# Two-layer trunk with recurrent, spatial-gating and forget-attention mixers and convolutional feed-forward blocks

A Trainium2 kernel in Tile, and a series of changes to it. Each change is traced through the code, then its result is given.

The kernel runs `mix0`, `ffn0`, `mix1` and `ffn1` over 1024 tokens of width 1024, with normalised activations held as the high and low parts `AH` and `AL`. `Weights` streams weight blocks by DMA and splits them into `wh` and `wl`, and each projection accumulates three products per block in PSUM. In `mix1`, `weave` alternates two generators: `chain` traces attention head by head, while `fill` traces `sgu` and the next pair's `qkv`, with `pace` turning a chain position into a number of filler steps. Pools `pl` and `pl2` hold tiles of `mix1`, and the DRAM tiles `cdr` and `ydr` carry the forget-gate sums and the mixer outputs. Dependencies recorded as the code is traced order the engines, and a tile takes its slot at its first write, once the slot's earlier tile has been released by all its accessors.

## The inputs

The reference program's inputs, by name, type and shape:

~~~text
x: float32 [1, 1024, 1024]
mix0_norm: float32 [1, 1024]
mix0_w_in: float32 [1, 1024, 2560]
lru_conv_w: float32 [1, 4, 512]
lru_conv_b: float32 [1, 512]
lru_wa: float32 [1, 8, 64, 64]
lru_ba: float32 [1, 512]
lru_wx: float32 [1, 8, 64, 64]
lru_bx: float32 [1, 512]
lru_lambda: float32 [1, 512]
sconv_w: float32 [1, 3, 512]
sconv_b: float32 [1, 512]
mix0_w_out: float32 [1, 1024, 1024]
mix1_norm: float32 [1, 1024]
mix1_w_in: float32 [1, 1024, 2568]
sgu_norm: float32 [1, 512]
sgu_w: float32 [1, 8, 128, 128]
sgu_b: float32 [1, 8, 128]
fox_bf: float32 [1, 8]
mix1_w_out: float32 [1, 1024, 1024]
ffn_norm: float32 [2, 1024]
ffn_up: float32 [2, 1024, 5632]
ffn_conv_w: float32 [2, 3, 5632]
ffn_conv_b: float32 [2, 5632]
ffn_down: float32 [2, 2816, 1024]
final_norm: float32 [1024]
~~~

## The kernel

This version passes the check below. Parts that the changes do not touch are left out, as marked.

~~~python
from contextlib import ExitStack
import concourse.bass as bass
import concourse.tile as tile
from concourse import mybir
from concourse.masks import make_identity
from concourse._compat import with_exitstack
F32 = mybir.dt.float32
F32R = mybir.dt.float32r
AF = mybir.ActivationFunctionType
ALU = mybir.AluOpType
AX = mybir.AxisListType
PSUM = bass.MemoryType.PSUM
DRAM = bass.MemoryType.DRAM
P = 128
T = 1024
H = 512
D = 1024
DC = 8
NH = 8
HD = 64
DFF = 2816
NF = DFF // P
EPS = 1e-6
LRU_C = 8.0
GROUPS = [3] * 6 + [4]
HALF = (slice(0, H), slice(H, T))
START = [(a[0], int(a[1])) for a in "r0 r1 s0 r2 s1 p0 r3 s2 p1 s3 p2 w0 p3".split()]
A_STEPS = ((), (0,), (1,), (2,), (3,), (4,), (5,), (6, 7))
def run(*gens):
    for g in gens:
        for _ in g:
            pass
def weave(main, fill, pace):
    done = 0
    for pos in main:
        want = pace(pos)
        while done < want and fill is not None:
            if next(fill, "end") == "end":
                fill = None
            done += 1
    if fill is not None:
        run(fill)
class Weights:
    def __init__(self, nc, pool, plan):
        self.nc, self.pool, self.plan = nc, pool, plan
        self.raw, self.ready = [], []
        self.n_dma = self.n_conv = self.n_get = 0
    def _dma(self):
        while self.n_dma < min(self.n_conv + 3, len(self.plan)):
            key, ap = self.plan[self.n_dma]
            k, m = ap.shape[1], ap.shape[2]
            w = self.pool.tile([P, DC, P], F32, tag="wst", bufs=3, name=f"wst{self.n_dma}")
            self.nc.sync.dma_start(w[:, :k, :m], ap)
            self.raw.append((w, k, m))
            self.n_dma += 1
    def ahead(self, depth=3, eng=None):
        self._dma()
        while self.n_conv < min(self.n_get + depth, len(self.plan)):
            w, k, m = self.raw[self.n_conv]
            wh = self.pool.tile([P, DC, P], F32R, tag="wh", bufs=3, name=f"wh{self.n_conv}")
            wl = self.pool.tile([P, DC, P], F32R, tag="wl", bufs=3, name=f"wl{self.n_conv}")
            self.nc.scalar.copy(wh[:, :k, :m], w[:, :k, :m])
            (eng or self.nc.vector).tensor_tensor(
                wl[:, :k, :m], w[:, :k, :m], wh[:, :k, :m].bitcast(F32), op=ALU.subtract)
            self.ready.append((wh, wl))
            self.n_conv += 1
            self._dma()
    def get(self, key):
        assert self.plan[self.n_get][0] == key, (self.plan[self.n_get][0], key)
        self.ahead()
        r = self.ready[self.n_get]
        self.n_get += 1
        return r
@with_exitstack
def trunk(ctx: ExitStack, tc: tile.TileContext, x, mix0_norm, mix0_w_in, lru_conv_w, lru_conv_b,
# ... lines 76 to 78 left out
    nc = tc.nc
    pe, act, dve, pool = nc.tensor, nc.scalar, nc.vector, nc.gpsimd
    x = x[0]
    out = out[0]
    def win(w, c0):
        return w[0, :, c0:c0 + P].rearrange("(k p) m -> p k m", p=P)
    plan = []
    if "mix0" in stages:
        for c in range(4):
            for nm, off in (("xa", 0), ("ga", 512), ("cp", 1024), ("vb", 2048), ("bp", 1536)):
                plan.append((f"0{nm}{c}", win(mix0_w_in, off + c * P)))
        for h in range(2):
            for oc in range(DC):
                plan.append((f"0o{h}{oc}", win(mix0_w_out, oc * P)))
    def plan_ffn(ly):
        def up(f):
            for nm, off in (("g", 0), ("v", DFF)):
                c0 = off + f * P
                plan.append((f"{ly}{nm}{f}",
                             ffn_up[ly, :, c0:c0 + P].rearrange("(k p) m -> p k m", p=P)))
        def dn(h, f0, n):
            for oc in range(DC):
                plan.append((f"{ly}d{h}{f0}{oc}",
                             ffn_down[ly, f0 * P:(f0 + n) * P, oc * P:(oc + 1) * P]
                             .rearrange("(k p) m -> p k m", p=P)))
        f0 = 0
        up(0)
        for n in GROUPS:
            for f in range(f0 + 1, f0 + n):
                up(f)
            if f0 + n < NF:
                up(f0 + n)
                dn("x", f0, n)
            elif f"ffn{ly}" == stages[-1]:
                for f in range(f0, NF - 1):
                    plan.append((f"{ly}t{f}", ffn_down[ly, f * P:(f + 1) * P, :]
                                 .rearrange("p (k m) -> p k m", m=P)))
            else:
                dn("0", f0, n)
                dn("1", f0, n)
# ... lines 119 to 121 left out
    if "mix1" in stages:
        def p_sgu(c):
            plan.append((f"1g{c}", win(mix1_w_in, 512 + c * P)))
            plan.append((f"1u{c}", win(mix1_w_in, c * P)))
        def p_qkv(c):
            for i, nm in enumerate("qkv"):
                plan.append((f"1{nm}{c}", win(mix1_w_in, 1024 + 512 * i + c * P)))
        p_qkv(0)
        for c in range(4):
# ... lines 131 to 133 left out
        for h in range(2):
            for oc in range(DC):
                plan.append((f"1o{h}{oc}", win(mix1_w_out, oc * P)))
    if "ffn1" in stages:
        plan_ffn(1)
    cp = ctx.enter_context(tc.tile_pool(name="const", bufs=1))
    wpool = ctx.enter_context(tc.tile_pool(name="wp", bufs=1))
    tmp = ctx.enter_context(tc.tile_pool(name="tmp", bufs=1))
    big = ctx.enter_context(tc.tile_pool(name="big", bufs=2, space=PSUM))
    dram = ctx.enter_context(tc.tile_pool(name="dr", bufs=1, space=DRAM))
    W = Weights(nc, wpool, plan)
    def t4(name):
        return tmp.tile([P, T], F32, tag="t4", bufs=4, name=name)
    def t2(name):
        return tmp.tile([P, H], F32, tag="t2", bufs=4, name=name)
    def pbig(name):
        return big.tile([P, T], F32, tag="big", name=name)
    sml = {}
    def open_sml(name):
        sml["cm"] = tc.tile_pool(name=f"sml{name}", bufs=4, space=PSUM)
        sml["p"] = sml["cm"].__enter__()
    def close_sml():
        sml["cm"].__exit__(None, None, None)
    open_sml("a")
    def psml(name):
        return sml["p"].tile([P, H], F32, tag="sml", name=name)
    eps = cp.tile([P, 1], F32, name="eps")
    dve.memset(eps, EPS)
    junk = cp.tile([P, 1], F32, name="junk")
    act.activation(junk, eps, AF.Abs_reciprocal_sqrt)
    ident = cp.tile([P, P], F32, name="ident")
    make_identity(nc, ident)
    ones = cp.tile([P, P], F32, name="ones")
    pool.memset(ones, 1.0 / D)
    def load_rows(name, groups):
        n = sum(r for _, r in groups)
        raw = tmp.tile([P, P], F32, tag="praw", bufs=2, name=f"raw_{name}")
        at, offs = 0, []
        for ap, r in groups:
            nc.sync.dma_start(raw[at:at + r, :], ap)
            offs.append(at)
            at += r
        t = cp.tile([P, n], F32, name=f"par_{name}")
        return t, offs, raw, n
    def turn_rows(t, offs, raw, n):
        ps = psml("pt")
        pe.transpose(ps[:, :n], raw[:n, :], ident[:n, :n])
        dve.tensor_copy(t, ps[:, :n])
        return t
    def r1(ap):
        return ap.rearrange("a (c p) -> (a c) p", p=P)
    AH = cp.tile([P, DC, T], F32R, name="AH")
    AL = cp.tile([P, DC, T], F32R, name="AL")
    st = {"hT": None, "pool": None}
    def open_h(name):
        st["pool"] = tc.tile_pool(name=f"h_{name}", bufs=1, side="right")
        p = st["pool"].__enter__()
        st["hT"] = p.tile([P, DC, T], F32, name=f"hT_{name}")
    def close_h():
        st["pool"].__exit__(None, None, None)
        st["hT"] = None
    hdr = dram.tile([P, DC, T], F32, name="hdr")
    class Norm:
        def __init__(self, half, gcol, name):
            self.h, self.gcol, self.name = half, gcol, f"{name}{half}"
            self.hT = st["hT"]
            self.ss = None
        def sq(self, c):
            s = HALF[self.h]
            t = self.ss = (t2(f"ss_{self.name}") if c == 0 else self.ss)
            if c == 0:
                act.activation(t, self.hT[:, c, s], AF.Square)
            else:
                q = t2(f"sq_{self.name}{c}")
                act.activation(q, self.hT[:, c, s], AF.Square)
                dve.tensor_tensor(t, t, q, op=ALU.add)
        def rstd(self):
            ps = psml(f"ms_{self.name}")
            pe.matmul(ps, ones, self.ss, start=True, stop=True)
            r0, q = t2(f"r0_{self.name}"), t2(f"q_{self.name}")
            act.activation(r0, ps, AF.Abs_reciprocal_sqrt, bias=eps)
            dve.scalar_tensor_tensor(q, ps, EPS, r0, op0=ALU.add, op1=ALU.mult)
            dve.scalar_tensor_tensor(q, q, -0.5, r0, op0=ALU.mult, op1=ALU.mult)
            dve.scalar_tensor_tensor(r0, q, 1.5, r0, op0=ALU.add, op1=ALU.mult)
            self.r = r0
        def chunk(self, c):
            s = HALF[self.h]
            y = t2(f"y_{self.name}{c}")
            dve.scalar_tensor_tensor(y, self.hT[:, c, s], self.gcol(c), self.r,
                                     op0=ALU.mult, op1=ALU.mult)
            split(AH[:, c, s], AL[:, c, s], y, pool if c % 2 else dve)
        def rest(self):
            self.rstd()
            for c in range(DC):
                self.chunk(c)
    def rsqrt_set():
        act.activation(junk, eps, AF.Abs_reciprocal_sqrt)
    def split(h, l, src, eng=None):
        act.copy(h, src)
        (eng or dve).tensor_tensor(l, src, h.bitcast(F32), op=ALU.subtract)
    def proj_half(ps, w, s, hook=None):
        wh, wl = w
        for k in range(DC):
            for i, (a, b) in enumerate(((wh, AH), (wh, AL), (wl, AH))):
                pe.matmul(ps, a[:, k], b[:, k, s], start=(k == 0 and i == 0),
                          stop=(k == DC - 1 and i == 2))
            if k == 3 and hook is not None:
                hook()
    def proj(key):
        w = W.get(key)
        ps = pbig(key)
        for s in HALF:
            proj_half(ps[:, s], w, s)
        return ps
    def proj_two(k1, k2, hook=None, between=None):
        w1, w2 = W.get(k1), W.get(k2)
        p1, p2 = pbig(k1), pbig(k2)
        for h, s in enumerate(HALF):
            for p_, w in ((p1, w1), (p2, w2)):
                proj_half(p_[:, s], w, s, hook)
                hook = None
            if h == 0 and between is not None:
                between()
        return p1, p2
    def conv(dst, src, taps, bias):
        n = len(taps)
        act.activation(dst, src, AF.Identity, scale=taps[n - 1], bias=bias)
        for j in range(n - 2, -1, -1):
            dl = n - 1 - j
            dve.scalar_tensor_tensor(dst[:, dl:], src[:, :T - dl], taps[j], dst[:, dl:],
                                     op0=ALU.mult, op1=ALU.add)
    def cols(t, off, n=1):
        return lambda c: t[:, off + c:off + c + 1]
    order = [s for s in ("mix0", "ffn0", "mix1", "ffn1") if s in stages] + ["fin"]
    sp_cm = tc.tile_pool(name="start", bufs=1)
    spl = sp_cm.__enter__()
    g0 = spl.tile([P, D], F32, name="g0")
    xs_, last = [], {}
    class Start:
        def __init__(self, half):
            self.h = half
            self.ss = spl.tile([P, 4, 4], F32, name=f"sss{half}")
        def load(self, tt):
            xt = spl.tile([P, D], F32, tag="x", bufs=5, name=f"x{tt}")
            nc.sync.dma_start(xt, x[tt * P:(tt + 1) * P, :])
            xs_.append(xt)
        def root(self, tt):
            y = t4(f"xn{tt}")
            sm = self.ss[:, tt % 4]
            v, r, q = sm[:, 1:2], sm[:, 2:3], sm[:, 3:4]
            act.activation(y, xs_[tt], AF.Square, accum_out=sm[:, 0:1])
            dve.tensor_scalar(v, sm[:, 0:1], 1.0 / D, EPS, op0=ALU.mult, op1=ALU.add)
            act.activation(r, v, AF.Abs_reciprocal_sqrt)
            dve.tensor_tensor(q, v, r, op=ALU.mult)
            dve.scalar_tensor_tensor(q, q, -0.5, r, op0=ALU.mult, op1=ALU.mult)
            dve.scalar_tensor_tensor(r, q, 1.5, r, op0=ALU.add, op1=ALU.mult)
            return y, r
        def scale(self, tt, y, r):
            dve.scalar_tensor_tensor(y, xs_[tt], r, g0, op0=ALU.mult, op1=ALU.mult)
        def put(self, tt, y):
            for q_ in range(2):
                ps = psml(f"xp{tt}{q_}")
                for i in range(4):
                    c = 4 * q_ + i
                    pe.transpose(ps[:, i * P:(i + 1) * P], y[:, c * P:(c + 1) * P], ident)
                src = ps.rearrange("p (i t) -> p i t", i=4)
                dst = slice(4 * q_, 4 * q_ + 4), slice(tt * P, (tt + 1) * P)
                last["act"] = act.copy(AH[:, dst[0], dst[1]], src)
                last["dve"] = dve.tensor_tensor(
                    AL[:, dst[0], dst[1]], src, AH[:, dst[0], dst[1]].bitcast(F32),
                    op=ALU.subtract)
# ... lines 305 to 346 left out
        def residual(oc):
            if ly:
                return
            xc = t4(f"xc{oc}").rearrange("p (n c) -> p n c", n=DC)
            nc.sync.dma_start(xc, x[:, oc * P:(oc + 1) * P].rearrange("(n p) c -> p n c", p=P))
            for h in range(2):
                ps = psml(f"xr{oc}{h}")
                for i in range(4):
                    pe.transpose(ps[:, i * P:(i + 1) * P], xc[:, 4 * h + i], ident)
                act.copy(hT[:, oc, HALF[h]], ps)
# ... lines 357 to 386 left out
    def load_cw(ly):
        w = [ffn_conv_w[ly, k].rearrange("(c p) -> c p", p=P) for k in range(3)]
        b = ffn_conv_b[ly].rearrange("(c p) -> c p", p=P)
        rows = (load_rows(f"c{ly}0", [(w[0], 44), (w[1], 44)]),
                load_rows(f"c{ly}1", [(w[2], 44), (b, 44)]))
        def turn():
            cw[ly] = [turn_rows(*r) for r in rows]
        return turn
    def ffn(ly, norms):
# ... lines 396 to 400 left out
        fp = tc.tile_pool(name=f"ffn{ly}", bufs=1)
        pl = fp.__enter__()
        def up_tail(f, pg, pv):
            g = t4(f"cg{ly}{f}")
            conv(g, pg, [t(f) for t in taps], bias(f))
            act.activation(g, g, AF.Silu)
            v = t4(f"cv{ly}{f}")
            conv(v, pv, [t(NF + f) for t in taps], bias(NF + f))
            dve.tensor_tensor(v, v, g, op=ALU.mult)
            ah = pl.tile([P, T], F32R, tag="ah", bufs=nbuf, name=f"ah{ly}{f}")
            al = pl.tile([P, T], F32R, tag="al", bufs=nbuf, name=f"al{ly}{f}")
            split(ah, al, v)
            return ah, al
        def up(f):
            if f == 0:
                pg, pv = proj_two(f"{ly}g{f}", f"{ly}v{f}", norms[1].rest)
            else:
                pg = proj(f"{ly}g{f}")
                pv = proj(f"{ly}v{f}")
            return up_tail(f, pg, pv)
        def down(h, tag, f0, a, oc):
            wh, wl = W.get(f"{ly}d{tag}{f0}{oc}")
            s = HALF[h]
            ps = psml(f"dp{ly}{f0}{h}{oc}")
            n = len(a)
            for k in range(n):
                ah, al = a[k]
                for i, (p_, q_) in enumerate(((wh, ah), (wh, al), (wl, ah))):
                    pe.matmul(ps, p_[:, k], q_[:, s], start=(k == 0 and i == 0),
                              stop=(k == n - 1 and i == 2))
            dve.tensor_tensor(hT[:, oc, s], ps, hT[:, oc, s], op=ALU.add)
        def down_both(f0, a, oc):
            wh, wl = W.get(f"{ly}dx{f0}{oc}")
            n = len(a)
            for h in range(2):
                s = HALF[h]
                ps = psml(f"dp{ly}{f0}{h}{oc}")
                for k in range(n):
                    ah, al = a[k]
                    for i, (p_, q_) in enumerate(((wh, ah), (wh, al), (wl, ah))):
                        pe.matmul(ps, p_[:, k], q_[:, s], start=(k == 0 and i == 0),
                                  stop=(k == n - 1 and i == 2))
                dve.tensor_tensor(hT[:, oc, s], ps, hT[:, oc, s], op=ALU.add)
        def finish(f0, a):
# ... lines 445 to 451 left out
            gf = pl.tile([P, D], F32, name="gf")
            nc.sync.dma_start(gf, final_norm.rearrange("(a d) -> a d", a=1).partition_broadcast(P))
            rsqrt_set()
            def residual(tt):
                r = t4(f"res{tt}")
                for q in range(2):
                    ps = psml(f"rt{tt}{q}")
                    for i in range(4):
                        pe.transpose(ps[:, i * P:(i + 1) * P],
                                     hT[:, 4 * q + i, tt * P:(tt + 1) * P], ident)
                    act.copy(r[:, HALF[q]], ps)
                return r
            def part(ps, tt, k0, k1):
                ts_ = slice(tt * P, (tt + 1) * P)
                for s in HALF:
                    for k in range(k0, k1):
                        (ah, al), (wh, wl) = a[k], ws[k]
                        for i, (p_, q_) in enumerate(((ah, wh), (al, wh), (ah, wl))):
                            pe.matmul(ps[:, s], p_[:, ts_], q_[:, s], start=(k == 0 and i == 0),
                                      stop=(k == n - 1 and i == 2), skip_group_check=True)
            def out_tile(tt, ps, r):
                o_ = t4(f"o{tt}")
                sm = pl.tile([P, 4], F32, tag="fsm", bufs=3, name=f"fsm{tt}")
# ... lines 475 to 501 left out
        for n in GROUPS:
            for f in range(f0 + 1, f0 + n):
                acts.append(up(f))
            if f0 + n < NF:
                nxt_act = up(f0 + n)
                for oc in range(DC):
                    down_both(f0, acts, oc)
                acts = [nxt_act]
            elif after == "fin":
                finish(f0, acts)
            else:
                new = [Norm(0, gcols[after], f"nf{ly}"), Norm(1, gcols[after], f"nf{ly}")]
                rsqrt_set()
                for h in range(2):
                    for oc in range(DC):
                        down(h, str(h), f0, acts, oc)
                        if after.startswith("mix"):
                            nc.sync.dma_start(hdr[:, oc, HALF[h]], hT[:, oc, HALF[h]])
                        if h == 1 and oc == 0:
                            new[0].rstd()
                        new[h].sq(oc)
                        for c in A_STEPS[oc] if h else ():
                            new[0].chunk(c)
            f0 += n
        fp.__exit__(None, None, None)
        return new
    def mix0(norms):
        pxa, pga = proj_two("0xa0", "0ga0", between=norms[1].rest)
        yp = tc.tile_pool(name="y0", bufs=1)
        ypl = yp.__enter__()
        Y = ypl.tile([P, DC, T], F32, name="Y0")
        lp = tc.tile_pool(name="l0", bufs=1)
        pl = lp.__enter__()
        small = pl.tile([P, 40], F32, name="lsm")
        lam = par[:, o_lam:o_lam + 4]
        al_, th, e, s_, s2, acc, sp4 = (small[:, 4 * i:4 * i + 4] for i in range(7))
        act.activation(al_, lam, AF.Abs)
        act.activation(th, al_, AF.Tanh, scale=1.0 / 32)
        dve.tensor_scalar(e, th, 1.0, None, op0=ALU.add)
        dve.reciprocal(e, e)
# ... lines 542 to 558 left out
        for nm, wsrc in (("a", lru_wa), ("x", lru_wx)):
            raw = t2(f"gw{nm}").rearrange("p (c m) -> p c m", c=4)
            pool.memset(raw, 0.0)
            v = wsrc[0].rearrange("(c e) i j -> e i c j", e=2)
            for e_ in range(2):
                r = slice(64 * e_, 64 * e_ + 64)
                pool.dma_start(raw[r, :, r], v[e_])
            h_ = pl.tile([P, 4, P], F32R, name=f"gwh{nm}")
            l_ = pl.tile([P, 4, P], F32R, name=f"gwl{nm}")
            with tc.issue_after(last["act"].ins), tc.issue_after(last["dve"].ins):
                split(h_, l_, raw)
            gw.append((h_, l_))
        def lt(name, bufs=1, dt=F32):
            return pl.tile([P, T], dt, tag=name[:-1], bufs=bufs, name=name)
        def gate(name, w, c, xh, xl):
            out_ = []
            for hh, s in enumerate(HALF):
                ps = psml(f"{name}{hh}")
                for i, (a, b) in enumerate(((w[0], xh), (w[0], xl), (w[1], xh))):
                    pe.matmul(ps, a[:, c], b[:, s], start=i == 0, stop=i == 2)
                out_.append((ps, s))
            return out_
        lw = [cols(par, o_lw + 4 * j) for j in range(4)]
        sw = [cols(par, o_sw + 4 * j) for j in range(3)]
        lb, sb = cols(par, o_lb), cols(par, o_sb)
        ba, bx = cols(par, o_ba), cols(par, o_bx)
        def y_put(c, h):
            split(AH[:, c, HALF[h]], AL[:, c, HALF[h]], Y[:, c, HALF[h]])
        for c in range(4):
# ... lines 588 to 595 left out
            gg = lt(f"gg{c}")
            act.activation(gg, pga, AF.Gelu_apprx_tanh)
            pcp = proj(f"0cp{c}")
            cpr = t4(f"cpr{c}")
# ... lines 600 to 603 left out
            for ps, s in pra:
                act.activation(r[:, s], ps, AF.Sigmoid, bias=ba(c))
            for ps, s in pix:
                act.activation(ig[:, s], ps, AF.Sigmoid, bias=bx(c))
            act.activation(r, r, AF.Tanh, scale=sp4[:, c:c + 1])
            w = lt(f"w{c}")
            dve.tensor_scalar(w, r, 1.0, None, op0=ALU.add)
# ... lines 611 to 623 left out
            if c == 3:
                for c_ in range(DC - 1):
                    y_put(c_, 0)
                for s in HALF:
                    dve.tensor_tensor(Y[:, 7, s], pbp[:, s], sc[:, s], op=ALU.mult)
                    if s is HALF[0]:
                        y_put(7, 0)
            else:
                dve.tensor_tensor(Y[:, 4 + c, :], pbp, sc, op=ALU.mult)
        lp.__exit__(None, None, None)
# ... lines 634 to 636 left out
    def mix1(norms):
        norms[1].rest()
        close_h()
        lp = tc.tile_pool(name="l1", bufs=1)
        pl = lp.__enter__()
        lp2 = tc.tile_pool(name="l1b", bufs=1)
        pl2 = lp2.__enter__()
        pfill = psml
        def half(key, w, s):
            ps = pfill(key)
            wh, wl = w
            for k in range(DC):
                for i, (a, b) in enumerate(((wh, AH), (wh, AL), (wl, AH))):
                    pe.matmul(ps, a[:, k], b[:, k, s], start=(k == 0 and i == 0),
                              stop=(k == DC - 1 and i == 2))
                yield ps
        fraw = pl2.tile([P, DC, NH], F32, name="fraw")
        pool.dma_start(fraw, mix1_w_in[0, :, 2560:2568].rearrange("(k p) m -> p k m", p=P))
        fst = pl2.tile([P, DC, 16], F32R, name="fst")
        split(fst[:, :, 0:8], fst[:, :, 8:16], fraw)
        bf = pl2.tile([8, 1], F32, name="bf")
        pool.dma_start(bf, fox_bf.rearrange("a h -> h a"))
        sel = pl2.tile([16, 8], F32, name="sel")
        dve.tensor_tensor(sel, ident[0:16, 0:8], ident[0:16, 8:16], op=ALU.add)
        cdr = dram.tile([NH, T], F32, name="cdr")
        ydr = dram.tile([P, DC, T], F32, name="ydr")
        lx, on8, cr = t4("lx"), t4("on8"), t4("cr")
        pool.memset(on8[:8], 1.0)
        f_rows = []
        def f_half(hh):
            s = HALF[hh]
            pf = pfill(f"f{hh}")
            for k in range(DC):
                for i, b in enumerate((AH, AL)):
                    pe.matmul(pf[0:16], fst[:, k], b[:, k, s], start=(k == 0 and i == 0),
                              stop=(k == DC - 1 and i == 1))
            rows = t2(f"frow{hh}")
            act.copy(rows[0:16], pf[0:16])
            f_rows.append(rows)
        def f_logit(hh):
            s, rows = HALF[hh], f_rows[hh]
            pg = psml(f"fl{hh}")
            pe.matmul(pg[0:8], sel, rows[0:16], start=True, stop=True)
            dve.tensor_scalar(lx[0:8, s], pg[0:8], bf, None, op0=ALU.add)
        def f_end():
            act.activation(cr[0:8], lx[0:8], AF.Abs)
            act.activation(cr[0:8], cr[0:8], AF.Sigmoid)
            act.activation(cr[0:8], cr[0:8], AF.Ln)
            dve.scalar_tensor_tensor(lx[0:8], lx[0:8], 0.0, cr[0:8], op0=ALU.min, op1=ALU.add)
            dve.tensor_tensor_scan(cr[0:8], on8[0:8], lx[0:8], 0.0, op0=ALU.mult, op1=ALU.add)
            nc.sync.dma_start(cdr, cr[0:8])
        stk, cbs = {}, {}
        def load_c(h_):
            cbs[h_] = (pl if h_ % 2 else pl2).tile([P, T], F32, tag="cb", name=f"cb{h_}")
            nc.sync.dma_start(cbs[h_], cdr[h_:h_ + 1, :].partition_broadcast(P))
        def qkv(pr, first=False):
            e, o_ = 2 * pr, 2 * pr + 1
            late = pr % 2
            for h_ in (e, o_):
                p_, n_ = (pl, 1) if late and h_ == o_ else (pl2, 2)
                stk[h_] = [p_.tile([P, T], F32R, tag=t, bufs=n_, name=f"{t}{h_}")
                           for t in ("qs", "kh")]
                stk[h_].append(p_.tile([P, DC, P], F32R, tag="vv", bufs=n_, name=f"vv{h_}"))
            kl = (pl if late else pl2).tile([P, T], F32R, tag="kl", bufs=1, name=f"kl{pr}")
            stk[e].append(kl[0:64])
            stk[o_].append(kl[64:128])
            lo, hi = slice(0, 64), slice(64, 128)
            def tail_q(ps, s):
                for h_, r, nr in ((e, lo, hi), (o_, hi, lo)):
                    q = stk[h_][0]
                    act.activation(q[r, s], ps[r], AF.Copy, scale=-(HD ** -0.5))
                    dve.scalar_tensor_tensor(q[nr, s], ps[r], -(HD ** -0.5), q[r, s].bitcast(F32),
                                             op0=ALU.mult, op1=ALU.subtract)
            def tail_k(ps, s):
                for h_, r, nr in ((e, lo, hi), (o_, hi, lo)):
                    k_ = stk[h_][1]
                    act.copy(k_[r, s], ps[r])
                    dve.tensor_tensor(kl[r, s], ps[r], k_[r, s].bitcast(F32), op=ALU.subtract)
                    pool.tensor_copy(k_[nr, s], k_[r, s].bitcast(F32))
            def tail_v(ps, s, hh):
                v = t2(f"v{pr}{hh}")
                act.copy(v, ps)
                pt = pfill(f"vt{pr}{hh}")
                for i in range(4):
                    pe.transpose(pt[:, i * P:(i + 1) * P], v[:, i * P:(i + 1) * P], ident)
                pv = pt.rearrange("p (n c) -> p n c", n=4)
                for h_, r in ((e, lo), (o_, hi)):
                    vv = stk[h_][2][:, 4 * hh:4 * hh + 4]
                    act.copy(vv[:, :, lo], pv[:, :, r])
                    dve.tensor_tensor(vv[:, :, hi], pv[:, :, r], vv[:, :, lo].bitcast(F32),
                                      op=ALU.subtract)
            def one(nm, w, hh):
                s = HALF[hh]
                for ps in half(f"1{nm}{pr}{hh}", w, s):
                    yield
                {"q": tail_q, "k": tail_k}[nm](ps, s) if nm != "v" else tail_v(ps, s, hh)
                yield
            if first:
                ws = [W.get(f"1{nm}{pr}") for nm in "qkv"]
                for hh in range(2):
                    for nm, w in zip("qkv", ws):
                        yield from one(nm, w, hh)
                        if hh and nm == "q":
                            f_half(0)
                            f_half(1)
                        elif hh and nm == "k":
                            f_logit(0)
                            f_logit(1)
                            f_end()
            else:
                for nm in "qkv":
                    w = W.get(f"1{nm}{pr}")
                    for hh in range(2):
                        yield from one(nm, w, hh)
        def attn(h_):
            qs, kh, vv, kl = stk[h_]
            cb = cbs[h_]
            r0 = 64 * (h_ % 2)
            qr = qs[r0:r0 + 64]
            pts = {}
            def soft(j):
                n = (j + 1) * P
                q_ = slice(j * P, n)
                S = pbig(f"S{h_}{j}")
                for a in range(0, n, H):
                    b = min(a + H, n)
                    pe.matmul(S[:, a:b], qs[:, q_], kh[:, a:b], start=True, stop=False)
                    pe.matmul(S[:, a:b], qr[:, q_], kl[:, a:b], start=False, stop=True)
                cm = pl.tile([P, P], F32, tag="cm", bufs=2, name=f"cm{h_}{j}")
                pool.affine_select(cm, cb[:, q_], [[-1, P]], ALU.is_ge, 1e30, base=0,
                                   channel_multiplier=1)
                sm = pl.tile([P, 4], F32, tag="sm", bufs=4, name=f"sm{h_}{j}")
                Pt = t4(f"P{h_}{j}")
                if j:
                    dve.tensor_tensor_reduce(Pt[:, :j * P], cb[:, :j * P], S[:, :j * P], 1.0, 3e38,
                                             ALU.add, ALU.min, sm[:, 0:1])
                dve.tensor_tensor_reduce(Pt[:, q_], cm, S[:, q_], 1.0, sm[:, 0:1] if j else 3e38,
                                         ALU.add, ALU.min, sm[:, 1:2])
                act.activation(Pt[:, :n], Pt[:, :n], AF.Exp, bias=sm[:, 1:2], scale=-1.0,
                               accum_out=sm[:, 2:3])
                dve.reciprocal(sm[:, 3:4], sm[:, 2:3])
                dve.tensor_scalar(Pt[:, :n], Pt[:, :n], sm[:, 3:4], None, op0=ALU.mult)
                pts[j] = Pt
            def pv(g):
# ... lines 781 to 783 left out
                def mm(m, th, tl):
                    for i in range(2):
                        kb = 2 * m + i
                        c0 = P if kb == 2 * g + 1 else 0
                        w_ = 256 - c0
                        for z, t in enumerate((th, tl)):
                            pe.matmul(acc[:, c0:256], vv[:, kb], t[:, 256 * i:256 * i + w_],
                                      start=(kb == 0 and z == 0),
                                      stop=(kb == 2 * g + 1 and z == 1), skip_group_check=True)
                for m in range(g + 1):
                    pt = psml(f"pt{h_}{g}{m}")
                    a = 0
                    for i in range(2):
                        kb = 2 * m + i
                        for src in ((j1,) if kb == 2 * g + 1 else (j0, j1)):
                            pe.transpose(pt[:, a:a + P], src[:, kb * P:(kb + 1) * P], ident)
                            a += P
                    th = pl.tile([P, H], F32R, tag="th", bufs=2, name=f"th{h_}{g}{m}")
                    tl = pl.tile([P, H], F32R, tag="tl", bufs=2, name=f"tl{h_}{g}{m}")
                    act.copy(th[:, :a], pt[:, :a])
                    dve.tensor_tensor(tl[:, :a], pt[:, :a], th[:, :a].bitcast(F32),
                                      op=ALU.subtract)
                    if todo is not None:
                        mm(*todo)
                    todo = (m, th, tl)
                    yield
                mm(*todo)
                yt = pl.tile([64, 256], F32, tag="yt", bufs=3, name=f"yt{h_}{g}")
                act.copy(yt, acc[64:128, :256])
                dve.tensor_tensor(yt, acc[0:64, :256], yt, op=ALU.add)
                nc.sync.dma_start(ydr[r0:r0 + 64, 4 + h_ // 2, 256 * g:256 * g + 256], yt)
            return soft, pv
        def chain(heads):
            fs = None
            for h_ in heads:
                soft, pv = attn(h_)
                soft(0)
                yield h_ + 0.02
                soft(1)
                if h_ + 1 < NH:
                    load_c(h_ + 1)
                yield h_ + 0.04
                if fs is not None:
                    yield from at(fs[1](3), h_ + 0.05, 0.05)
                for g in range(3):
                    soft(2 * g + 2)
                    yield h_ + 0.2 + 0.25 * g
                    soft(2 * g + 3)
                    yield h_ + 0.25 + 0.25 * g
                    yield from at(pv(g), h_ + 0.25 + 0.25 * g, 0.1)
                fs = soft, pv
            yield from at(fs[1](3), heads[-1] + 0.9, 0.1)
        def at(gen, pos, span):
            for i, _ in enumerate(gen):
                yield pos + span * (i + 1) / 5
        def sgu(c):
            raw = t2(f"sw{c}")[:, :256].rearrange("p (e s) -> p e s", e=2)
            nc.sync.dma_start(raw, sgu_w[0, 2 * c:2 * c + 2].rearrange("e t s -> t e s"))
            gain = pl2.tile([P, P], F32, tag="gain", name=f"gain{c}")
            nc.sync.dma_start(gain, sgu_norm[0:1, c * P:(c + 1) * P].partition_broadcast(P))
            pool.affine_select(raw, raw, [[0, 2], [-1, P]], ALU.is_ge, 0.0, base=0,
                               channel_multiplier=1)
            wth = pl2.tile([P, 2, P], F32R, tag="wth", name=f"wth{c}")
            wtl = pl2.tile([P, 2, P], F32R, tag="wtl", name=f"wtl{c}")
            pw = pfill(f"pw{c}")
            for e in range(2):
                pe.transpose(pw[:, e * P:(e + 1) * P], raw[:, e], ident)
            pw_ = pw[:, :256].rearrange("p (e s) -> p e s", e=2)
            act.copy(wth, pw_)
            dve.tensor_tensor(wtl, pw_, wth.bitcast(F32), op=ALU.subtract)
            yield
            sg = pl2.tile([P, T], F32, tag="sg", name=f"sg{c}")
            gvh = pl2.tile([P, T], F32R, tag="gvh", name=f"gvh{c}")
            gvl = pl2.tile([P, T], F32R, tag="gvl", name=f"gvl{c}")
            w = W.get(f"1g{c}")
            for hh, s in enumerate(HALF):
                gz = t2(f"gz{c}{hh}")
                for ps in half(f"1g{c}{hh}", w, s):
                    yield
                act.activation(gz, ps, AF.Gelu_apprx_tanh)
                yield
                pt = pfill(f"gt{c}{hh}")
                for i in range(4):
                    pe.transpose(pt[:, i * P:(i + 1) * P], gz[:, i * P:(i + 1) * P], ident)
                sq = t2(f"gs{c}{hh}")
                act.activation(sq, pt, AF.Square)
                sm = pl2.tile([P, 4, 8], F32, tag="gsm", bufs=2, name=f"gsm{c}{hh}")
                v, r, q = sm[:, 0], sm[:, 1], sm[:, 2]
                dve.tensor_reduce(v, sq.rearrange("p (n d) -> p n d", d=HD), axis=AX.X, op=ALU.add)
                dve.tensor_scalar(v, v, 1.0 / HD, EPS, op0=ALU.mult, op1=ALU.add)
                act.activation(r, v, AF.Abs_reciprocal_sqrt)
                dve.tensor_tensor(q, v, r, op=ALU.mult)
                dve.scalar_tensor_tensor(q, q, -0.5, r, op0=ALU.mult, op1=ALU.mult)
                dve.scalar_tensor_tensor(r, q, 1.5, r, op0=ALU.add, op1=ALU.mult)
                gv = sq
                dve.tensor_tensor(gv.rearrange("p (n d) -> p n d", d=HD),
                                  pt.rearrange("p (n d) -> p n d", d=HD),
                                  r.unsqueeze(2).broadcast_to([P, 8, HD]), op=ALU.mult)
                g3 = gv.rearrange("p (n d) -> p n d", n=4)
                dve.tensor_tensor(g3, g3, gain.unsqueeze(1).broadcast_to([P, 4, P]), op=ALU.mult)
                split(gvh[:, s], gvl[:, s], gv)
                yield
            g3h, g3l = (t.rearrange("p (n d) -> p n d", n=8) for t in (gvh, gvl))
            sg3 = sg.rearrange("p (n d) -> p n d", n=8)
            for e in range(2):
                d_ = slice(e * HD, (e + 1) * HD)
                pm = pfill(f"pm{c}{e}")
                for i, (a, b) in enumerate(((wth, g3h), (wth, g3l), (wtl, g3h))):
                    pe.matmul(pm, a[:, e], b[:, :, d_], start=i == 0, stop=i == 2)
                act.activation(sg3[:, :, d_], pm.rearrange("p (n d) -> p n d", d=HD), AF.Identity,
                               bias=par[:, o_gb + 2 * c + e:o_gb + 2 * c + e + 1])
                yield
            w = W.get(f"1u{c}")
            for hh, s in enumerate(HALF):
                for ps in half(f"1u{c}{hh}", w, s):
                    yield
                u = t2(f"u{c}{hh}")
                act.activation(u, ps, AF.Gelu_apprx_tanh)
                yield
                pt = pfill(f"mt{c}{hh}")
                for i in range(4):
                    n = 4 * hh + i
                    pe.transpose(pt[:, i * P:(i + 1) * P], sg[:, n * P:(n + 1) * P], ident)
                dve.tensor_tensor(u, pt, u, op=ALU.mult)
                nc.sync.dma_start(ydr[:, c, s], u)
                yield
        def fill():
            for pr in range(4):
                yield from sgu(pr)
                if pr < 3:
                    yield from qkv(pr + 1)
        run(qkv(0, first=True))
        load_c(0)
        NS, NQ = 39, 54
        marks = [0, NS]
        for pr in range(3):
            marks += [(pr + 1) * (NS + NQ) + 12, (pr + 1) * (NS + NQ) + NS]
        marks[-1] = 3 * (NS + NQ) + 12 + (NS - 12) // 2
        marks.append(3 * (NS + NQ) + NS)
        def pace(pos):
            i = int(pos)
            return marks[i] + (pos - i) * (marks[i + 1] - marks[i])
        weave(chain(range(8)), fill(), pace)
        lp2.__exit__(None, None, None)
        lp.__exit__(None, None, None)
        def y_half(h):
            for c in range(DC):
                y = t2(f"yr{h}{c}")
                nc.sync.dma_start(y, ydr[:, c, HALF[h]])
                split(AH[:, c, HALF[h]], AL[:, c, HALF[h]], y)
        y_half(0)
        return out_proj(1, lambda: y_half(1))
    for s_ in order[:-1]:
        if s_ == "mix0":
            norm = mix0(norm)
        elif s_ == "mix1":
            norm = mix1(norm)
        else:
            norm = ffn(int(s_[-1]), norm)
    close_h()
    close_sml()
_INS = ['x', 'mix0_norm', 'mix0_w_in', 'lru_conv_w', 'lru_conv_b', 'lru_wa', 'lru_ba', 'lru_wx',
# ... lines 946 to 948 left out
_OUTS = [((1, 1024, 1024), 'float32')]
def kernel(**inputs):
# ... lines 951 to 957 left out
    for name in _INS:
        a = _np.ascontiguousarray(inputs[name])
        arrays[f"in_{name}_dram"] = a
        args.append(nc.dram_tensor(f"in_{name}_dram", a.shape, _mybir.dt.from_np(a.dtype), kind="ExternalInput").ap())
    for i, (shape, dtype) in enumerate(_OUTS):
        dt = _mybir.dt.from_np(_np.dtype(dtype))
        args.append(nc.dram_tensor(f"out_{i}_dram", shape, dt, kind="ExternalOutput").ap())
# ... lines 965 to 970 left out
~~~

## The check

Each version is built for the chip and then run in the instruction-level simulator with its race detector on. The run must end, and the outputs must be finite and agree with the reference within bounds. A version can fail by a data race (a PSUM bank conflict among them), a semaphore race, a deadlock, NaN or inf, wrong values, a read of memory that it has not written, or a refusal by the build. The simulator fills memory that was never written with NaN and refuses most reads of bytes that still belong to an earlier tile. Tile gives a tile its slot at its first write; tiles of one tag take their slots in the order in which the code first writes them, while other ready work may be reordered; a deadlock over slots is found when the kernel is built.

## Change 1, to the kernel above

~~~diff
--- before.py
+++ after.py
@@ -21,6 +21,7 @@
 DFF = 2816
 NF = DFF // P
 EPS = 1e-6
+LEAD = 20
 LRU_C = 8.0
 GROUPS = [3] * 6 + [4]
 HALF = (slice(0, H), slice(H, T))
@@ -30,8 +31,7 @@
     for g in gens:
         for _ in g:
             pass
-def weave(main, fill, pace):
-    done = 0
+def weave(main, fill, pace, done=0):
     for pos in main:
         want = pace(pos)
         while done < want and fill is not None:
@@ -736,10 +736,10 @@
                 for hh in range(2):
                     for nm, w in zip("qkv", ws):
                         yield from one(nm, w, hh)
-                        if hh and nm == "q":
+                        if not hh and nm == "v":
                             f_half(0)
                             f_half(1)
-                        elif hh and nm == "k":
+                        elif hh and nm == "q":
                             f_logit(0)
                             f_logit(1)
                             f_end()
@@ -836,6 +836,17 @@
         def at(gen, pos, span):
             for i, _ in enumerate(gen):
                 yield pos + span * (i + 1) / 5
+        mhalf = pl2.tile([P, 8], F32, name="mhalf")
+        pool.memset(mhalf, -0.5)
+        hb = pl2.tile([P, NH], F32, name="hb")
+        act.mul(hb, par[:, o_gb:o_gb + NH], 0.5)
+        def gelu2(dst, ps):
+            k = 0.7978845608028654
+            act.activation(dst, ps, AF.Square)
+            act.activation(dst, dst, AF.Copy, scale=k * 0.044715, bias=k)
+            dve.tensor_tensor(dst, ps, dst, op=ALU.mult)
+            act.activation(dst, dst, AF.Tanh)
+            dve.scalar_tensor_tensor(dst, dst, 1.0, ps, op0=ALU.add, op1=ALU.mult)
         def sgu(c):
             raw = t2(f"sw{c}")[:, :256].rearrange("p (e s) -> p e s", e=2)
             nc.sync.dma_start(raw, sgu_w[0, 2 * c:2 * c + 2].rearrange("e t s -> t e s"))
@@ -860,7 +871,7 @@
                 gz = t2(f"gz{c}{hh}")
                 for ps in half(f"1g{c}{hh}", w, s):
                     yield
-                act.activation(gz, ps, AF.Gelu_apprx_tanh)
+                gelu2(gz, ps)
                 yield
                 pt = pfill(f"gt{c}{hh}")
                 for i in range(4):
@@ -870,11 +881,11 @@
                 sm = pl2.tile([P, 4, 8], F32, tag="gsm", bufs=2, name=f"gsm{c}{hh}")
                 v, r, q = sm[:, 0], sm[:, 1], sm[:, 2]
                 dve.tensor_reduce(v, sq.rearrange("p (n d) -> p n d", d=HD), axis=AX.X, op=ALU.add)
-                dve.tensor_scalar(v, v, 1.0 / HD, EPS, op0=ALU.mult, op1=ALU.add)
-                act.activation(r, v, AF.Abs_reciprocal_sqrt)
+                dve.tensor_scalar(v, v, 0.25 / HD, EPS, op0=ALU.mult, op1=ALU.add)
+                pool.tensor_tensor(r, v, mhalf, op=ALU.pow)
                 dve.tensor_tensor(q, v, r, op=ALU.mult)
-                dve.scalar_tensor_tensor(q, q, -0.5, r, op0=ALU.mult, op1=ALU.mult)
-                dve.scalar_tensor_tensor(r, q, 1.5, r, op0=ALU.add, op1=ALU.mult)
+                dve.scalar_tensor_tensor(q, q, -0.25, r, op0=ALU.mult, op1=ALU.mult)
+                dve.scalar_tensor_tensor(r, q, 0.75, r, op0=ALU.add, op1=ALU.mult)
                 gv = sq
                 dve.tensor_tensor(gv.rearrange("p (n d) -> p n d", d=HD),
                                   pt.rearrange("p (n d) -> p n d", d=HD),
@@ -891,14 +902,14 @@
                 for i, (a, b) in enumerate(((wth, g3h), (wth, g3l), (wtl, g3h))):
                     pe.matmul(pm, a[:, e], b[:, :, d_], start=i == 0, stop=i == 2)
                 act.activation(sg3[:, :, d_], pm.rearrange("p (n d) -> p n d", d=HD), AF.Identity,
-                               bias=par[:, o_gb + 2 * c + e:o_gb + 2 * c + e + 1])
+                               scale=0.5, bias=hb[:, 2 * c + e:2 * c + e + 1])
                 yield
             w = W.get(f"1u{c}")
             for hh, s in enumerate(HALF):
                 for ps in half(f"1u{c}{hh}", w, s):
                     yield
                 u = t2(f"u{c}{hh}")
-                act.activation(u, ps, AF.Gelu_apprx_tanh)
+                gelu2(u, ps)
                 yield
                 pt = pfill(f"mt{c}{hh}")
                 for i in range(4):
@@ -915,7 +926,7 @@
         run(qkv(0, first=True))
         load_c(0)
         NS, NQ = 39, 54
-        marks = [0, NS]
+        marks = [LEAD, NS + 8]
         for pr in range(3):
             marks += [(pr + 1) * (NS + NQ) + 12, (pr + 1) * (NS + NQ) + NS]
         marks[-1] = 3 * (NS + NQ) + 12 + (NS - 12) // 2
@@ -923,7 +934,11 @@
         def pace(pos):
             i = int(pos)
             return marks[i] + (pos - i) * (marks[i + 1] - marks[i])
-        weave(chain(range(8)), fill(), pace)
+        filler = fill()
+        for _ in range(LEAD):
+            next(filler)
+        if True:
+            weave(chain(range(8)), filler, pace, LEAD)
         lp2.__exit__(None, None, None)
         lp.__exit__(None, None, None)
         def y_half(h):
~~~

The forget-gate steps move earlier, `LEAD` filler steps run before the chain, and `sgu` uses `gelu2` and a `pow` on `pool`. Two things are to be checked: whether the factor two in `gz` and `u` is cancelled by the changed constants and `hb`, and whether under the new `marks` each head's `stk` tiles are written before `attn` reads them and after their slots' earlier readers.

In `gelu2` the tanh argument is k·x·(1 + 0.044715·x²), and the last line forms (tanh + 1)·x, twice the Gelu. The squares in `v` are then four times too large, and `0.25 / HD` restores the mean before `EPS`. `pow` gives v^-0.5, and the step with `-0.25` and `0.75` returns half the reciprocal root, so `gv` is 2·½ = 1 times the reference. `sg` is 0.5·`pm` plus the halved bias in `hb`; multiplied by the doubled `u`, the factor is again 1.

`sgu` yields 43 times and `qkv` 54 times, so the k tails of pairs 1, 2 and 3 end at filler steps 79, 176 and 273. Before `soft(0)` of heads 2, 4 and 6 the last positions are 1.81, 3.81 and 5.81, where 94, 186 and 279 steps are done. The v tails end at 97, 194 and 291, before that pair's `pv`.

`qs2`, `qs5` and `qs6` are first written at steps 52, 149 and 246, after the last `soft` of heads 0, 2 and 4 at 39, 124 and 217. `vv2`, `vv5` and `vv6` are first written at 88, 185 and 282, after the last `pv` of those heads at 53, 138 and 231. `qs4` and `qs7`, at 149 and 246, come after the last `soft` of heads 1 and 3 at 88 and 179. Releases wait for every accessor.

Verdict: it passes the check.

Result: the version passed the check.

## Change 2, on top of change 1

~~~diff
--- before.py
+++ after.py
@@ -871,21 +871,21 @@
                 gz = t2(f"gz{c}{hh}")
                 for ps in half(f"1g{c}{hh}", w, s):
                     yield
-                gelu2(gz, ps)
+                act.activation(gz, ps, AF.Gelu_apprx_tanh)
                 yield
                 pt = pfill(f"gt{c}{hh}")
                 for i in range(4):
                     pe.transpose(pt[:, i * P:(i + 1) * P], gz[:, i * P:(i + 1) * P], ident)
                 sq = t2(f"gs{c}{hh}")
                 act.activation(sq, pt, AF.Square)
-                sm = pl2.tile([P, 4, 8], F32, tag="gsm", bufs=2, name=f"gsm{c}{hh}")
+                sm = pl.tile([P, 4, 8], F32, tag="gsm", bufs=2, name=f"gsm{c}{hh}")
                 v, r, q = sm[:, 0], sm[:, 1], sm[:, 2]
                 dve.tensor_reduce(v, sq.rearrange("p (n d) -> p n d", d=HD), axis=AX.X, op=ALU.add)
-                dve.tensor_scalar(v, v, 0.25 / HD, EPS, op0=ALU.mult, op1=ALU.add)
-                pool.tensor_tensor(r, v, mhalf, op=ALU.pow)
+                dve.tensor_scalar(v, v, 1.0 / HD, EPS, op0=ALU.mult, op1=ALU.add)
+                act.activation(r, v, AF.Abs_reciprocal_sqrt)
                 dve.tensor_tensor(q, v, r, op=ALU.mult)
-                dve.scalar_tensor_tensor(q, q, -0.25, r, op0=ALU.mult, op1=ALU.mult)
-                dve.scalar_tensor_tensor(r, q, 0.75, r, op0=ALU.add, op1=ALU.mult)
+                dve.scalar_tensor_tensor(q, q, -0.5, r, op0=ALU.mult, op1=ALU.mult)
+                dve.scalar_tensor_tensor(r, q, 1.5, r, op0=ALU.add, op1=ALU.mult)
                 gv = sq
                 dve.tensor_tensor(gv.rearrange("p (n d) -> p n d", d=HD),
                                   pt.rearrange("p (n d) -> p n d", d=HD),
~~~

The gate half of `sgu` returns to `AF.Gelu_apprx_tanh` and `AF.Abs_reciprocal_sqrt` with the earlier constants, and `gsm` moves to `pl`. Two things are to be checked: whether the scales of `gz`, `r`, `sg` and `u` still multiply to the reference value with `gelu2` and `hb` kept, and whether `gsm` in `pl` has its own tag, room and two safely reused slots.

`gz` is now the plain Gelu g. The sum of its squares times `1.0 / HD` plus `EPS` is `v`, and the step with `-0.5` and `1.5` returns the full reciprocal root in `r`, so `gv` is g·r. The version it starts from formed 2g times r/2, the same product, so `gvh`, `gvl` and `pm` keep their scale. `sg` is still 0.5·`pm` plus the halved bias from `hb`, and `u` from `gelu2` is twice the Gelu. The final multiply of `pt` and `u` gives ½·2 = 1.

`gsm` is 4 × 8 × 4 = 128 bytes per partition, 256 for two slots. `pl` and `pl2` are open over the same span, so moving 256 bytes leaves their sum unchanged. `attn` uses the tag `sm` in `pl`, which is a different tag. Eight `gsm` tiles are written in order, and each from the third on takes the slot of the one two halves earlier. That tile's last reader is the multiply by `r.unsqueeze(2)`, traced well before, and its release depends on all accessors. None of them needs the newer tile, so both slots are reused safely.

Verdict: it passes the check.

Result: the version passed the check.

## Change 3, to the kernel above

~~~diff
--- before.py
+++ after.py
@@ -685,10 +685,7 @@
             dve.scalar_tensor_tensor(lx[0:8], lx[0:8], 0.0, cr[0:8], op0=ALU.min, op1=ALU.add)
             dve.tensor_tensor_scan(cr[0:8], on8[0:8], lx[0:8], 0.0, op0=ALU.mult, op1=ALU.add)
             nc.sync.dma_start(cdr, cr[0:8])
-        stk, cbs = {}, {}
-        def load_c(h_):
-            cbs[h_] = (pl if h_ % 2 else pl2).tile([P, T], F32, tag="cb", name=f"cb{h_}")
-            nc.sync.dma_start(cbs[h_], cdr[h_:h_ + 1, :].partition_broadcast(P))
+        stk = {}
         def qkv(pr, first=False):
             e, o_ = 2 * pr, 2 * pr + 1
             late = pr % 2
@@ -697,6 +694,7 @@
                 stk[h_] = [p_.tile([P, T], F32R, tag=t, bufs=n_, name=f"{t}{h_}")
                            for t in ("qs", "kh")]
                 stk[h_].append(p_.tile([P, DC, P], F32R, tag="vv", bufs=n_, name=f"vv{h_}"))
+                stk[h_].append(p_.tile([P, T], F32, tag="cb", bufs=1, name=f"cb{h_}"))
             kl = (pl if late else pl2).tile([P, T], F32R, tag="kl", bufs=1, name=f"kl{pr}")
             stk[e].append(kl[0:64])
             stk[o_].append(kl[64:128])
@@ -748,9 +746,10 @@
                     w = W.get(f"1{nm}{pr}")
                     for hh in range(2):
                         yield from one(nm, w, hh)
+            for h_ in (e, o_):
+                nc.sync.dma_start(stk[h_][3], cdr[h_:h_ + 1, :].partition_broadcast(P))
         def attn(h_):
-            qs, kh, vv, kl = stk[h_]
-            cb = cbs[h_]
+            qs, kh, vv, cb, kl = stk[h_]
             r0 = 64 * (h_ % 2)
             qr = qs[r0:r0 + 64]
             pts = {}
@@ -820,8 +819,6 @@
                 soft(0)
                 yield h_ + 0.02
                 soft(1)
-                if h_ + 1 < NH:
-                    load_c(h_ + 1)
                 yield h_ + 0.04
                 if fs is not None:
                     yield from at(fs[1](3), h_ + 0.05, 0.05)
@@ -843,8 +840,8 @@
             nc.sync.dma_start(gain, sgu_norm[0:1, c * P:(c + 1) * P].partition_broadcast(P))
             pool.affine_select(raw, raw, [[0, 2], [-1, P]], ALU.is_ge, 0.0, base=0,
                                channel_multiplier=1)
-            wth = pl2.tile([P, 2, P], F32R, tag="wth", name=f"wth{c}")
-            wtl = pl2.tile([P, 2, P], F32R, tag="wtl", name=f"wtl{c}")
+            wth = pl.tile([P, 2, P], F32R, tag="wth", name=f"wth{c}")
+            wtl = pl.tile([P, 2, P], F32R, tag="wtl", name=f"wtl{c}")
             pw = pfill(f"pw{c}")
             for e in range(2):
                 pe.transpose(pw[:, e * P:(e + 1) * P], raw[:, e], ident)
@@ -852,9 +849,9 @@
             act.copy(wth, pw_)
             dve.tensor_tensor(wtl, pw_, wth.bitcast(F32), op=ALU.subtract)
             yield
-            sg = pl2.tile([P, T], F32, tag="sg", name=f"sg{c}")
-            gvh = pl2.tile([P, T], F32R, tag="gvh", name=f"gvh{c}")
-            gvl = pl2.tile([P, T], F32R, tag="gvl", name=f"gvl{c}")
+            sg = pl.tile([P, T], F32, tag="sg", name=f"sg{c}")
+            gvh = pl.tile([P, T], F32R, tag="gvh", name=f"gvh{c}")
+            gvl = pl.tile([P, T], F32R, tag="gvl", name=f"gvl{c}")
             w = W.get(f"1g{c}")
             for hh, s in enumerate(HALF):
                 gz = t2(f"gz{c}{hh}")
@@ -913,7 +910,6 @@
                 if pr < 3:
                     yield from qkv(pr + 1)
         run(qkv(0, first=True))
-        load_c(0)
         NS, NQ = 39, 54
         marks = [0, NS]
         for pr in range(3):
~~~

The `cb` tiles are now allocated and loaded in `qkv` instead of `load_c`, and five `sgu` tiles move to `pl`. Two things are to be checked: whether `weave` resumes each `qkv` past its last yield, to its `cb` DMAs, before `soft(0)` of that pair reads `cb`, and whether `cb0` and `cb1` can share the single `cb` slot of `pl2` without a deadlock.

The DMAs into `cb` stand after the last yield of `qkv`. `sgu` yields 1 + 20 + 2 + 20 = 43 times and `qkv` 6 × 9 = 54 times, so `qkv(1)` reaches its last yield at filler step 97 and its DMAs are traced only in step 98. The last position of head 1 is 1.81, where `pace` gives 39 + 0.81 × 66 = 92.46, so `weave` stops at 93 steps. The chain then traces `soft(0)` of head 2, whose `pool.affine_select(cm, cb[:, q_], ...)` reads `cb2` before any line has written it. No write is recorded for that read to wait for.

`cb0`, `cb1` and `cb2` all use the single `cb` slot of `pl2`. The first write of `cb1` waits for the softs of head 0 to release `cb0`; they need nothing from `cb1`, and other ready work may pass that DMA, so no circle closes. `cb1` then owns the slot. The early read of `cb2` falls on bytes that still belong to `cb1`, and a chip would use head 1's decay row there.

Verdict: it reads memory that it has not written, or goes out of bounds.

Result: the version read memory that it had not written, or went out of bounds.

~~~text
RuntimeError: Attempt to read data for sbuf tensor cb2_7794 (id: 793) accessed memory that's potentially conflicting with
  - cb1_7073 (line 697, id: 705)
~~~

## Change 4, on top of change 1

~~~diff
--- before.py
+++ after.py
@@ -854,8 +854,8 @@
             nc.sync.dma_start(gain, sgu_norm[0:1, c * P:(c + 1) * P].partition_broadcast(P))
             pool.affine_select(raw, raw, [[0, 2], [-1, P]], ALU.is_ge, 0.0, base=0,
                                channel_multiplier=1)
-            wth = pl2.tile([P, 2, P], F32R, tag="wth", name=f"wth{c}")
-            wtl = pl2.tile([P, 2, P], F32R, tag="wtl", name=f"wtl{c}")
+            wth = pl.tile([P, 2, P], F32R, tag="wth", name=f"wth{c}")
+            wtl = pl.tile([P, 2, P], F32R, tag="wtl", name=f"wtl{c}")
             pw = pfill(f"pw{c}")
             for e in range(2):
                 pe.transpose(pw[:, e * P:(e + 1) * P], raw[:, e], ident)
@@ -863,9 +863,9 @@
             act.copy(wth, pw_)
             dve.tensor_tensor(wtl, pw_, wth.bitcast(F32), op=ALU.subtract)
             yield
-            sg = pl2.tile([P, T], F32, tag="sg", name=f"sg{c}")
-            gvh = pl2.tile([P, T], F32R, tag="gvh", name=f"gvh{c}")
-            gvl = pl2.tile([P, T], F32R, tag="gvl", name=f"gvl{c}")
+            sg = pl.tile([P, T], F32, tag="sg", name=f"sg{c}")
+            gvh = pl.tile([P, T], F32R, tag="gvh", name=f"gvh{c}")
+            gvl = pl.tile([P, T], F32R, tag="gvl", name=f"gvl{c}")
             w = W.get(f"1g{c}")
             for hh, s in enumerate(HALF):
                 gz = t2(f"gz{c}{hh}")
~~~

The `sgu` tiles `wth`, `wtl`, `sg`, `gvh` and `gvl` are now taken from pool `pl` instead of `pl2`. Two things are to be checked: whether `pl`, with these tags beside those of `attn` and `qkv`, still fits in SBUF next to `pl2`, and whether each single slot is rewritten for the next `c` only after the matmuls and transposes of the previous one have read it.

`wth` and `wtl` are 2 × 128 × 4 = 1024 bytes per partition each, and `sg`, `gvh` and `gvl` are 1024 × 4 = 4096 bytes each, 14336 bytes in all. `lp` and `lp2` are entered before the first of these tiles and left together after `weave`, so the two pools occupy SBUF over the same span. What `pl2` loses `pl` gains, and the sum is unchanged. The tags printed for `attn` and `qkv` in `pl` include `th` and `tl` but none of the five names, so each tile has its own single slot.

`wth`, `wtl`, `gvh` and `gvl` are last read by the matmuls into `pm`, and `sg` by the eight transposes into `pt` of the `u` half. All of these lie inside `sgu(c)`, and `fill` traces it to its end, then a whole `qkv`, before `sgu(c + 1)` writes any of the five. Each new first write waits for the old tile's release, which depends on every reader. Those readers need only operands traced before them, so each wait ends and no slot is overwritten early.

Verdict: it passes the check.

Result: the version passed the check.

## Change 5, to the kernel above

~~~diff
--- before.py
+++ after.py
@@ -697,6 +697,7 @@
                 stk[h_] = [p_.tile([P, T], F32R, tag=t, bufs=n_, name=f"{t}{h_}")
                            for t in ("qs", "kh")]
                 stk[h_].append(p_.tile([P, DC, P], F32R, tag="vv", bufs=n_, name=f"vv{h_}"))
+                stk[h_].append(p_.tile([P, T], F32, tag="cb", bufs=1, name=f"cb{h_}"))
             kl = (pl if late else pl2).tile([P, T], F32R, tag="kl", bufs=1, name=f"kl{pr}")
             stk[e].append(kl[0:64])
             stk[o_].append(kl[64:128])
@@ -748,9 +749,10 @@
                     w = W.get(f"1{nm}{pr}")
                     for hh in range(2):
                         yield from one(nm, w, hh)
+            for h_ in (e, o_):
+                nc.sync.dma_start(stk[h_][3], cdr[h_:h_ + 1, :].partition_broadcast(P))
         def attn(h_):
-            qs, kh, vv, kl = stk[h_]
-            cb = cbs[h_]
+            qs, kh, vv, cb, kl = stk[h_]
             r0 = 64 * (h_ % 2)
             qr = qs[r0:r0 + 64]
             pts = {}
@@ -820,8 +822,6 @@
                 soft(0)
                 yield h_ + 0.02
                 soft(1)
-                if h_ + 1 < NH:
-                    load_c(h_ + 1)
                 yield h_ + 0.04
                 if fs is not None:
                     yield from at(fs[1](3), h_ + 0.05, 0.05)
@@ -913,7 +913,6 @@
                 if pr < 3:
                     yield from qkv(pr + 1)
         run(qkv(0, first=True))
-        load_c(0)
         NS, NQ = 39, 54
         marks = [0, NS]
         for pr in range(3):
~~~

Each head's `cb` tile is now allocated in `qkv` and filled by a DMA at its end, and the `load_c` calls are removed. Two things are to be checked: whether `cb0` and `cb1`, both in `pl2` with `bufs=1`, can take turns in one slot, and whether the filler reaches the DMAs after `qkv`'s last yield before the chain traces `soft(0)` of that pair.

`run(qkv(0, first=True))` traces the DMA into `cb0` and then the one into `cb1`, both in `pl2` with one slot. The first write of `cb1` waits for the release of `cb0`, which depends on the eight softs of head 0. Those softs read `qs`, `kh`, `kl` and `cb` of head 0 and nothing of `cb1`, and other ready work may pass the waiting DMA. The two tiles take turns, and `cb1` then owns the slot.

`sgu(0)` yields 43 times and `qkv(1)` 54 times, so the last yield of `qkv(1)` is filler step 97, and the DMAs behind it are traced in step 98. Head 1 ends at position 1.81, where `pace` gives 39 + 0.81 × 66 = 92.46 and `weave` stops at 93. The next thing traced is `soft(0)` of head 2, whose `pool.affine_select` reads `cb[:, q_]` from `cb2`. No write of `cb2` precedes that read, so no dependency makes it wait for the row. `cb2` shares the `pl2` slot, and the read meets bytes that still belong to `cb1`; a chip would take head 1's row.

Verdict: it reads memory that it has not written, or goes out of bounds.

Result: the version read memory that it had not written, or went out of bounds.

~~~text
RuntimeError: Attempt to read data for sbuf tensor cb2_7794 (id: 793) accessed memory that's potentially conflicting with
  - cb1_7073 (line 700, id: 705)
~~~
